# A change to a kernel

A Trainium2 kernel in raw Bass. Each change is traced through the code before it is run; then its result is given, and at the end why.

## The inputs

From the reference program:

~~~python
D_MODEL = 1024
BATCH = 1
SEQ = 2048
DEPTH = 1
CHUNK = 64
D_MIX = D_MODEL
EPS = 1e-5
NEG = -1e30
F_FLOOR = 1e-6
A_DK = 128
A_DV = 128
A_WIDTH = D_MIX // 2
A_HEADS = A_WIDTH // A_DV
A_CHUNK = 16
POOL_WINDOWS = (2, 4, 8, 16)
B_GROUPS = 4
B_WIDTH = D_MIX // 4
B_GDIM = B_WIDTH // B_GROUPS
C_WIDTH = D_MIX - A_WIDTH - B_WIDTH
C_HEAD_DIM = 64
C_Q_HEADS = C_WIDTH // C_HEAD_DIM
C_KV_HEADS = 2
C_KV_WIDTH = C_KV_HEADS * C_HEAD_DIM
WINDOW = 128
N_PREV_CHUNKS = WINDOW // CHUNK - 1
D_IN = 3 * A_WIDTH + B_WIDTH + C_WIDTH + 2 * C_KV_WIDTH + D_MIX
ALPHA = (2.0 * DEPTH) ** 0.25
BETA = (8.0 * DEPTH) ** -0.25
kernel_name = 'hybrid_hgrn2_pool_swa_sink_deepnorm'
_drawn_inputs = setup_inputs
def setup_inputs(seed: int = 0) -> dict:
    key = jax.random.key(seed)
    ks = jax.random.split(key, 12)
    f32 = jnp.float32
    x = jax.random.normal(ks[0], (BATCH, SEQ, D_MODEL), f32)
    w_in = jax.random.normal(ks[1], (DEPTH, D_MODEL, D_IN), f32) * D_MODEL ** -0.5
    b_in = 0.02 * jax.random.normal(ks[2], (DEPTH, D_IN), f32)
    lb_logits = 0.5 * jax.random.normal(ks[3], (DEPTH, A_WIDTH), f32)
    a_norm_gain = 1.0 + 0.05 * jax.random.normal(ks[4], (DEPTH, A_WIDTH), f32)
    pool_w = jax.random.normal(ks[5], (DEPTH, B_GROUPS, B_GDIM, B_GDIM), f32) * B_GDIM ** -0.5
    pool_scale = 1.0 + 0.05 * jax.random.normal(ks[6], (DEPTH, B_WIDTH), f32)
    attn_sinks = 0.5 * jax.random.normal(ks[7], (DEPTH, C_Q_HEADS), f32)
    w_out = jax.random.normal(ks[8], (DEPTH, D_MIX, D_MODEL), f32) * (D_MIX ** -0.5) * BETA
    b_out = 0.02 * jax.random.normal(ks[9], (DEPTH, D_MODEL), f32)
    ln_gain = 1.0 + 0.05 * jax.random.normal(ks[10], (DEPTH, D_MODEL), f32)
    ln_bias = 0.02 * jax.random.normal(ks[11], (DEPTH, D_MODEL), f32)
    return {'x': x, 'w_in': w_in, 'b_in': b_in, 'lb_logits': lb_logits,
            'a_norm_gain': a_norm_gain, 'pool_w': pool_w, 'pool_scale': pool_scale,
            'attn_sinks': attn_sinks, 'w_out': w_out, 'b_out': b_out,
            'ln_gain': ln_gain, 'ln_bias': ln_bias}
def setup_inputs(seed=0):
    import zlib
    import numpy as np
    out = dict(_drawn_inputs(seed))
    spreads = {}
    factors = {'b_in': 6.34,
     'a_norm_gain': 5.684,
     'pool_scale': 8.0,
     'attn_sinks': 8.0,
     'b_out': 3.5,
     'ln_bias': 2.835}
    for name, (base, spread) in spreads.items():
        noise = np.random.default_rng([zlib.crc32(name.encode()), seed]).standard_normal(out[name].shape)
        drawn = base * np.exp(spread * noise) if base else spread * noise
        out[name] = __import__('jax').numpy.asarray(drawn.astype(out[name].dtype))
    for name, factor in factors.items():
        out[name] = (out[name] * factor).astype(out[name].dtype)
    return out
~~~

## The kernel

This version passes the check below. Parts that the changes do not touch are left out, as marked.

~~~python
from contextlib import ExitStack
import numpy as np
import concourse.bass as bass
from concourse import mybir
F32 = mybir.dt.float32
F32R = mybir.dt.float32r
I32 = mybir.dt.int32
ALU = mybir.AluOpType
ACT = mybir.ActivationFunctionType
AX = mybir.AxisListType
P = 128
D = 1024
SEQ = 2048
TB = 512
BLOCKS = SEQ // TB
KT = D // P
A_HEADS, B_TILES, KV = 4, 2, 2
HD = 64
EPS = 1e-5
F_FLOOR = 1e-6
NEG = -1e30
ALPHA = 2.0 ** 0.25
SCALE = HD ** -0.5
EXP_CAP = 2.0 ** 60
POOL_WINDOWS = (2, 4, 8, 16)
PAD = 16
CHUNK = 128
CHUNKS = TB // CHUNK
PAIRS = TB // P
LEVELS = (8, 16, 32, 64)
IN_UNITS = 26
OUT_UNITS = 8
UNITS = IN_UNITS + OUT_UNITS
XP = KT // 2
ROWS = TB // P
U_CQ, U_CK, U_CV, U_B = 0, 2, 3, 4
U_HEAD = (6, 10, 14, 18)
U_LOGITS = 5
U_GATE = (9, 13, 17, 21, 22, 23, 24, 25)
CHAINS = tuple(sorted(U_GATE + U_HEAD + tuple(u + 1 for u in U_HEAD)))
M_C, M_B, M_A = 0, 2, 4
PR_BIN, PR_LB, PR_GAIN, PR_PSC, PR_SINK = 0, 26, 30, 34, 36
PR_N = 40
K_ID, K_MEAN, K_R16, K_R128, K_PEN, K_CORR, K_WINV, K_MASK = 0, 128, 256, 768, 1280, 1408, 1440, 1442
K_N = K_MASK + 128 + 4 * 64
def column_order():
    a, b, c, kv = 512, 256, 256, 128
    q0, f0, i0 = 0, a, 2 * a
    u0 = 3 * a
    c0 = u0 + b
    k0, v0, z0 = c0 + c, c0 + c + kv, c0 + c + 2 * kv
    def heads(base, g):
        return np.concatenate([base + (j * 2 + g) * HD + np.arange(HD) for j in range(KV)])
    tiles = [heads(c0, 0), heads(c0, 1), k0 + np.arange(P), v0 + np.arange(P)]
    tiles += [u0 + t * P + np.arange(P) for t in range(B_TILES)]
    tiles += [None] * (IN_UNITS - len(tiles))
    for h, u in enumerate(U_HEAD):
        tiles[u:u + 3] = [base + h * P + np.arange(P) for base in (f0, q0, i0)]
    for u, m in zip(U_GATE, mixing_order()):
        tiles[u] = z0 + m
    return tiles
def mixing_order():
    tiles = [2 * 256 + 256 + np.concatenate([(j * 2 + g) * HD + np.arange(HD) for j in range(KV)]) for g in range(2)]
    tiles += [512 + t * P + np.arange(P) for t in range(B_TILES)]
    return tiles + [h * P + np.arange(P) for h in range(A_HEADS)]
def constants():
    k = np.zeros((P, K_N), np.float32)
    t = np.arange(TB)
    k[:, K_ID:K_ID + P] = np.eye(P)
    k[:, K_MEAN:K_MEAN + P] = 1.0 / P
    k[:, K_R16:K_R16 + TB] = t % 16 != 0
    k[:, K_R128:K_R128 + TB] = t % CHUNK != 0
    k[0:HD, K_PEN:K_PEN + HD] = NEG
    for g, w in enumerate(POOL_WINDOWS):
        rows = slice((g % 2) * HD, (g % 2) * HD + HD)
        k[rows, K_CORR + (g // 2) * PAD:K_CORR + (g // 2 + 1) * PAD] = w / np.minimum(np.arange(PAD) + 1, w)
        k[rows, K_WINV + g // 2] = 1.0 / w
    s, tt = np.arange(P)[:, None], np.arange(P)[None, :]
    k[:, K_MASK:K_MASK + P] = (s // 8 == tt // 8) & (s <= tt)
    for n, lv in enumerate(LEVELS):
        upper = (tt // lv % 2 == 1)[0]
        m = (s // (2 * lv) == tt // (2 * lv)) & (s // lv % 2 == 0)
        k[:, K_MASK + P + 64 * n:K_MASK + P + 64 * (n + 1)] = m[:, upper]
    return k
def schedule():
    table = [([], []) for _ in range(UNITS)]
    MID, AFTER = 0, 1
    def put(n, half, *step):
        table[n][half].append(step)
    for h, u in enumerate(U_HEAD):
        for c in range(CHUNKS):
            put(u + 5 + c, MID, "chunk_out", h, c)
            put(u + 4 + c, MID if c else AFTER, "chunk_scores", h, c)
        put(u + 8, AFTER, "norm", h)
    put(4, AFTER, "v_turn", 0)
    put(5, MID, "v_turn", 1)
    for p in range(PAIRS):
        put(7 + p, AFTER, "attend", p)
    for p in range(PAIRS):
        put(U_LOGITS + 1 + p, MID, "normalise", p)
        put(U_LOGITS + 2 + p, MID, "p_turn", p)
    for p in range(PAIRS):
        put(U_LOGITS + p, AFTER, "logits", p)
    for t in range(B_TILES):
        put(6 + t, AFTER, "windows", t)
        put(8 + t, MID, "pool_mix", t)
    for c, u in enumerate(CHAINS):
        put(u + 1, MID, "sigmoid", c)
        put(u + (2 if u in (U_GATE[0], U_GATE[-1]) else 1), MID, "use_sigmoid", c)
    for h, u in enumerate(U_HEAD):
        put(u + 1, AFTER, "log_decay", h)
        put(u + 2, MID, "differences", h)
        put(u + 2, AFTER, "exponentials", h)
        put(u + 3, MID, "products", h)
    for s in range(ROWS):
        put(25 + s, AFTER, "residual", s)
    put(IN_UNITS + 3, AFTER, "take_rows", 0)
    return table
def unit_bank(n):
    return n if n < 4 else n % 2
def w_slot(u):
    u %= UNITS
    return 1 if u == UNITS - 1 else u % 3
HEAD_PIECES = [("w", 0), ("w", 1), ("w", 2)]
SPLITS = [[("w", n + 3)] for n in range(IN_UNITS)]
SPLITS += [[("x", XP + j), ("w", IN_UNITS + 3 + j)] for j in range(XP)]
SPLITS += [[], [("w", 33)], [("w", 34)], [("w", 35), ("w", 36)]]
BODY_PIECES = [p for after in SPLITS for p in after]
AHEAD_LOADS = 2
PER = {
    "unit_done": UNITS, "w_hi": UNITS, "w_lo": UNITS, "x_hi": XP, "x_lo": XP,
    "proj_taken": IN_UNITS, "e_ready": 16, "d_ready": 16, "sig_ready": 16, "sig_used": 8,
    "floored": A_HEADS, "logf_ready": A_HEADS, "diff_ready": 6 * A_HEADS, "exp_ready": 6 * A_HEADS,
    "prep_done": A_HEADS, "turned": 16, "scores_done": 16, "turn_taken": 16, "scores_taken": 16,
    "chunk_done": 16, "o_taken": 16, "state_ready": 16, "mean_done": A_HEADS, "mean_taken": A_HEADS,
    "inv_ready": A_HEADS, "norm_done": A_HEADS,
    "v_turned": 2, "v_taken": 2, "logits_done": PAIRS, "max_ready": PAIRS, "p_exp": PAIRS, "p_ready": PAIRS,
    "p_turned": PAIRS, "pt_taken": PAIRS, "attend_done": PAIRS, "attend_taken": PAIRS, "carry_done": 1,
    "pooled": B_TILES, "pool_done": B_TILES, "pool_taken": B_TILES,
    "mix_ready": KT, "x_in": 16 * ROWS, "y_taken": 2 * ROWS,
    "var_ready": 2, "rstd_ready": 2, "nmr_ready": 1, "normed": 2, "scaled": 2, "pool_row": 2, "dve_row": 2,
    "out_landed": 16 * ROWS,
}
AHEAD = ("y_taken", "out_landed")
def trunk_kernel(nc, xt, xr, w, params, consts, pool_w, b_out, ln_gain, ln_bias, out):
    S_TABLE = schedule()
    with ExitStack() as ctx:
        def sb(name, shape, dt=F32):
            return ctx.enter_context(nc.sbuf_tensor(name, shape, dt))
        def bank(n):
            return ctx.enter_context(nc.psum_tensor(f"bank{n}", [P, 512], F32))
        sem = {name: ctx.enter_context(nc.semaphore(name)) for name in PER}
        raw_in = [ctx.enter_context(nc.semaphore(f"raw_in{i}")) for i in range(2)]
        first_x_in = [ctx.enter_context(nc.semaphore(f"first_x_in{j}")) for j in range(XP)]
        params_in = ctx.enter_context(nc.semaphore("params_in"))
        consts_in = ctx.enter_context(nc.semaphore("consts_in"))
        rest_in = ctx.enter_context(nc.semaphore("rest_in"))
        dve_ready = ctx.enter_context(nc.semaphore("dve_setup"))
        act_ready = ctx.enter_context(nc.semaphore("act_setup"))
        dve_step = ctx.enter_context(nc.semaphore("dve_step"))
        act_step = ctx.enter_context(nc.semaphore("act_step"))
        banks = [bank(n) for n in range(8)]
        raw = [sb(f"raw{i}", [P, 1024]) for i in range(2)]
        w_hi = [sb(f"w_hi{i}", [P, 1024], F32R) for i in range(3)]
        w_lo = [sb(f"w_lo{i}", [P, 1024], F32R) for i in range(3)]
        xt_hi = sb("xt_hi", [P, KT, TB], F32R)
        xt_lo = sb("xt_lo", [P, KT, TB], F32R)
        mix_hi = sb("mix_hi", [P, KT, TB], F32R)
        mix_lo = sb("mix_lo", [P, KT, TB], F32R)
        mixed = sb("mixed", [P, KT, TB])
        par = sb("par", [P, PR_N])
        nbin = sb("nbin", [P, IN_UNITS])
        kc = sb("kc", [P, K_N])
        pw = sb("pw", [P, B_TILES, P])
        bout = sb("bout", [P, D])
        gain = sb("gain", [P, D])
        beta = sb("beta", [P, D])
        lb = sb("lb", [P, A_HEADS])
        lb_tmp = sb("lb_tmp", [P, 3, A_HEADS])
        one_lb = sb("one_lb", [P, A_HEADS])
        nsink = sb("nsink", [P, 4])
        eps = sb("eps", [P, 1])
        ident = kc[:, K_ID:K_ID + P]
        mean_w = kc[:, K_MEAN:K_MEAN + P]
        masks = kc[:, K_MASK:K_N].bitcast(I32)
        lin = [sb(f"lin{i}", [P, TB]) for i in range(2)]
        sig = [sb(f"sig{i}", [P, TB]) for i in range(2)]
        q = sb("q", [P, TB])
        k = sb("k", [P, TB])
        logf = sb("logf", [P, TB])
        b16 = sb("b16", [P, TB])
        b128 = logf
        heads = [sb(f"heads{i}", [P, 10, TB]) for i in range(2)]
        N_Q8, N_K8, N_L, N_QIN, N_KEND, N_EIN, N_V = 0, 1, 2, 6, 7, 8, 9
        state = sb("state", [P, A_HEADS, P])
        kv_nat = [sb(f"kv_nat{i}", [P, 2 * P]) for i in range(2)]
        sct = [sb(f"sct{i}", [P, P]) for i in range(2)]
        osq = [sb(f"osq{i}", [P, TB]) for i in range(2)]
        kt_ = sb("kt_", [P, HD + TB])
        vt_ = sb("vt_", [P, HD + TB])
        qt = [heads[1][:, i, :] for i in range(2)]
        v_win = [heads[1][:, 2 + i, :] for i in range(2)]
        prob = [heads[1][:, 4 + i, :] for i in range(2)]
        pt = heads[1][:, 6, :]
        cmax = sb("cmax", [P, 2, 4])
        nm = sb("nm", [P, 2, 4])
        es = sb("es", [P, 2, 4])
        den = sb("den", [P, 2, 4])
        rden = sb("rden", [P, 2, 4])
        ub = sb("ub", [P, B_TILES, PAD + TB])
        spare = heads[1][:, 7:10, :].rearrange("p a t -> p (a t)")
        win = [spare[:, i * (PAD + TB):(i + 1) * (PAD + TB)] for i in range(2)]
        pooled = osq
        rows = heads[0][:, 0:8, :].rearrange("p (s h) t -> p s (h t)", s=ROWS)
        stats = sb("stats", [P, ROWS, 2, 6])
        mv = sb("mv", [P, ROWS, 2])
        rstd = sb("rstd", [P, ROWS])
        nmr = sb("nmr", [P, ROWS])
        def nth(b, name, n):
            return b * PER[name] + (n + (PER[name] if name in AHEAD else 0))
        def nth_before(b, name, n):
            return b * PER[name] + n
        def used_event(n):
            if n in U_GATE:
                return "mix_ready", U_GATE.index(n) + 1
            return "sig_used", 1 + [u for u in CHAINS if u not in U_GATE].index(n)
        block = ctx.enter_context(nc.Block())
        @block.sync
        def _(sp):
            pieces = HEAD_PIECES + BODY_PIECES + BODY_PIECES[:AHEAD_LOADS]
            def load(b, i):
                kind, n = pieces[i]
                if i >= 2:
                    k2, n2 = pieces[i - 2]
                    if b is None:
                        sp.wait_ge(sem[f"{k2}_lo"], n2 + 1)
                    else:
                        if i - 2 >= len(HEAD_PIECES) + len(BODY_PIECES):
                            n2 += PER[f"{k2}_lo"]
                        sp.wait_ge(sem[f"{k2}_lo"], nth(b, f"{k2}_lo", n2 + 1))
                src = w[n % UNITS] if kind == "w" else xt[b + 1, n - XP]
                sp.dma_start(raw[i % 2][:], src).then_inc(raw_in[i % 2], 16)
            load(None, 0)
            for j in range(XP):
                sp.dma_start(mixed[:, 2 * j:2 * j + 2, :], xt[0, j].rearrange("p (a t) -> p a t", a=2)).then_inc(first_x_in[j], 16)
            load(None, 1)
            sp.dma_start(par[:], params).then_inc(params_in, 16)
            load(None, 2)
            sp.dma_start(kc[:], consts).then_inc(consts_in, 16)
            for i in range(len(HEAD_PIECES), len(HEAD_PIECES) + AHEAD_LOADS):
                load(None, i)
            with sp.Fori(0, BLOCKS) as b:
                for i in range(len(HEAD_PIECES) + AHEAD_LOADS, len(pieces)):
                    load(b, i)
                    if pieces[i] == ("w", 26):
                        sp.wait_ge(sem["chunk_done"], nth(b, "chunk_done", 12))
                        sp.wait_ge(sem["out_landed"], nth_before(b, "out_landed", 16 * ROWS))
                    if pieces[i] in (("w", 26), ("w", 27)):
                        for s in range(2 * pieces[i][1] - 52, 2 * pieces[i][1] - 50):
                            sp.dma_start(rows[:, s, :], xr[b, s]).then_inc(sem["x_in"], 16)
                for i in range(2):
                    sp.wait_ge(sem["pool_row"], nth(b, "pool_row", i + 1))
                    sp.dma_start(out[b, i], rows[:, i, :]).then_inc(sem["out_landed"], 16)
                    sp.wait_ge(sem["dve_row"], nth(b, "dve_row", i + 1))
                    sp.dma_start(out[b, 2 + i], rows[:, 2 + i, :]).then_inc(sem["out_landed"], 16)
            sp.wait_ge(sem["out_landed"], PER["out_landed"] * (BLOCKS + 1))
            total = len(HEAD_PIECES) + AHEAD_LOADS + BLOCKS * len(BODY_PIECES)
            for i in range(2):
                sp.wait_ge(raw_in[i], 16 * ((total + 1 - i) // 2))
        @block.gpsimd
        def _(pool):
            pool.sem_inc(sem["out_landed"], PER["out_landed"])
            pool.wait_ge(rest_in, 16 * 7)
            with pool.Fori(0, BLOCKS) as b:
                for s in range(2):
                    pool.wait_ge(sem["scaled"], nth(b, "scaled", s + 1))
                    nc.gpsimd.tensor_tensor(rows[:, s, :], rows[:, s, :], beta[:], ALU.add).then_inc(sem["pool_row"], 1)
        @block.tensor
        def _(pe):
            def project(b, n, mid):
                o = banks[unit_bank(n)]
                ws = w_slot(n)
                pe.wait_ge(sem["w_lo"], nth(b, "w_lo", n + 1))
                if n < 4:
                    pe.wait_ge(sem["y_taken"], nth_before(b, "y_taken", n + 1))
                else:
                    pe.wait_ge(sem["proj_taken"], nth(b, "proj_taken", n - 3 if n < 6 else n - 1))
                for kt in range(KT):
                    if n == 0 and kt % 2 == 0:
                        pe.wait_ge(sem["x_lo"], nth(b, "x_lo", kt // 2 + 1))
                    if kt == KT // 2:
                        mid()
                    if kt == KT - 1 and 0 < n - U_LOGITS < PAIRS:
                        pe.wait_ge(sem["p_exp"], nth(b, "p_exp", n - U_LOGITS))
                    c = slice(kt * P, kt * P + P)
                    for step, (wx, xx) in enumerate(((w_hi, xt_hi), (w_hi, xt_lo), (w_lo, xt_hi))):
                        mm = nc.tensor.matmul(o[:], wx[ws][:, c], xx[:, kt, :],
                                              start=(kt == 0 and step == 0), stop=(kt == KT - 1 and step == 2))
                mm.then_inc(sem["unit_done"], 1)
            def project_out(b, n, mid):
                half, kp = divmod(n - IN_UNITS, 4)
                ws = w_slot(n)
                pe.wait_ge(sem["w_lo"], nth(b, "w_lo", n + 1))
                pe.wait_ge(sem["mix_ready"], nth(b, "mix_ready", 2 * kp + 2))
                if half == 1 and kp == 0:
                    pe.wait_ge(sem["o_taken"], nth(b, "o_taken", 16))
                    pe.wait_ge(sem["state_ready"], nth(b, "state_ready", 16))
                    pe.wait_ge(sem["mean_taken"], nth(b, "mean_taken", A_HEADS))
                    pe.wait_ge(sem["p_exp"], nth(b, "p_exp", PAIRS))
                for j in range(2):
                    if j == 1:
                        mid()
                    for s in range(ROWS):
                        if n == IN_UNITS and j == 0:
                            if s < 2:
                                pe.wait_ge(sem["proj_taken"], nth(b, "proj_taken", IN_UNITS - 1 + s))
                            elif s == 2:
                                pe.wait_ge(sem["scores_taken"], nth(b, "scores_taken", 16))
                            else:
                                pe.wait_ge(sem["turn_taken"], nth(b, "turn_taken", 16))
                        for step, (mx, wx) in enumerate(((mix_hi, w_hi), (mix_hi, w_lo), (mix_lo, w_hi))):
                            mm = nc.tensor.matmul(banks[4 * half + s][:], mx[:, 2 * kp + j, s * P:s * P + P],
                                                  wx[ws][:, j * 512:j * 512 + 512],
                                                  start=(kp == 0 and j == 0 and step == 0),
                                                  stop=(kp == 3 and j == 1 and step == 2))
                mm.then_inc(sem["unit_done"], 1)
            def v_turn(b, e):
                if e == 0:
                    pe.wait_ge(sem["proj_taken"], nth(b, "proj_taken", U_CV + 1))
                    pe.wait_ge(dve_ready, 2)
                    pe.wait_ge(consts_in, 16)
                    pe.wait_ge(sem["y_taken"], nth_before(b, "y_taken", 2 * ROWS))
                for p in range(PAIRS):
                    mm = nc.tensor.transpose(banks[2 + e][:, p * P:p * P + P], vt_[:, p * P + e * HD:p * P + e * HD + P], ident)
                mm.then_inc(sem["v_turned"], 1)
            def logits(b, p):
                for j in range(KV):
                    r = slice(j * HD, j * HD + HD)
                    for e in range(2):
                        at = p * P + e * HD
                        for g in range(2):
                            mm = nc.tensor.matmul(banks[6 + j][e * HD:e * HD + HD, g * P:g * P + P],
                                                  qt[g][r, at:at + HD], kt_[r, at:at + P], start=True, stop=True)
                mm.then_inc(sem["logits_done"], 1)
            def p_turn(b, p):
                pe.wait_ge(sem["p_ready"], nth(b, "p_ready", p + 1))
                if p:
                    pe.wait_ge(sem["pt_taken"], nth(b, "pt_taken", p))
                for h in range(4):
                    mm = nc.tensor.transpose(banks[4][:, h * P:h * P + P], prob[p % 2][:, h * P:h * P + P], ident)
                mm.then_inc(sem["p_turned"], 1)
            def attend(b, p):
                pe.wait_ge(sem["pt_taken"], nth(b, "pt_taken", p + 1))
                if p == 0:
                    pe.wait_ge(sem["v_taken"], nth(b, "v_taken", 2))
                else:
                    pe.wait_ge(sem["attend_taken"], nth(b, "attend_taken", p))
                pv = pt.rearrange("k (j g e t) -> k j g e t", j=2, g=2, e=2)
                ov = banks[5][:, 0:2 * P].rearrange("d (g e t) -> d g e t", g=2, e=2)
                for j in range(KV):
                    r = slice(j * HD, j * HD + HD)
                    for e in range(2):
                        mm = nc.tensor.matmul(ov[r, :, e, :], v_win[e][:, p * P + j * HD:p * P + j * HD + HD],
                                              pv[:, j, :, e, :], start=True, stop=True)
                mm.then_inc(sem["attend_done"], 1)
            def pool_mix(b, t):
                pe.wait_ge(rest_in, 16 * 7)
                pe.wait_ge(sem["pooled"], nth(b, "pooled", t + 1))
                pe.wait_ge(sem["v_taken"], nth(b, "v_taken", t + 1))
                nc.tensor.matmul(banks[2 + t][:], pw[:, t, :], pooled[t][:], start=True, stop=True).then_inc(sem["pool_done"], 1)
            def chunk_scores(b, h, c):
                i = h * CHUNKS + c
                hb = heads[h % 2]
                t = slice(c * CHUNK, c * CHUNK + CHUNK)
                if c == 0:
                    pe.wait_ge(sem["prep_done"], nth(b, "prep_done", h + 1))
                    pe.wait_ge(sem["proj_taken"], nth(b, "proj_taken", U_HEAD[h] + 3))
                if i == 0:
                    pe.wait_ge(sem["pool_taken"], nth(b, "pool_taken", B_TILES))
                else:
                    pe.wait_ge(sem["turn_taken"], nth(b, "turn_taken", i))
                nc.tensor.transpose(banks[3][:, 0:P], hb[:, N_KEND, t], ident)
                nc.tensor.transpose(banks[3][:, P:2 * P], hb[:, N_V, t], ident).then_inc(sem["turned"], 1)
                if i:
                    pe.wait_ge(sem["scores_taken"], nth(b, "scores_taken", i))
                nc.tensor.matmul(banks[2][:, 0:P], hb[:, N_K8, t], hb[:, N_Q8, t], start=True, stop=True)
                for n, lv in enumerate(LEVELS):
                    upper = hb[:, N_L + n, t].rearrange("d (g two t) -> d g two t", two=2, t=lv)[:, :, 1, :]
                    mm = nc.tensor.matmul(banks[2][:, P + 64 * n:P + 64 * n + 64], hb[:, N_L + n, t], upper, start=True, stop=True)
                mm.then_inc(sem["scores_done"], 1)
            def chunk_out(b, h, c):
                i = h * CHUNKS + c
                hb = heads[h % 2]
                t = slice(c * CHUNK, c * CHUNK + CHUNK)
                pe.wait_ge(sem["turn_taken"], nth(b, "turn_taken", i + 1))
                pe.wait_ge(sem["scores_taken"], nth(b, "scores_taken", i + 1))
                if i == 0:
                    pe.wait_ge(sem["attend_taken"], nth(b, "attend_taken", PAIRS))
                else:
                    pe.wait_ge(sem["state_ready"], nth(b, "state_ready", i))
                    pe.wait_ge(sem["o_taken"], nth(b, "o_taken", i))
                kn, vn = kv_nat[i % 2][:, 0:P], kv_nat[i % 2][:, P:2 * P]
                nc.tensor.matmul(banks[5][:, 0:P], kn, vn, start=True, stop=True)
                nc.tensor.matmul(banks[4][:, 0:P], vn, sct[i % 2][:], start=True, stop=False)
                nc.tensor.matmul(banks[4][:, 0:P], state[:, h, :], hb[:, N_QIN, t], start=False, stop=True).then_inc(sem["chunk_done"], 1)
            def norm(b, h):
                pe.wait_ge(sem["o_taken"], nth(b, "o_taken", h * CHUNKS + CHUNKS))
                if h:
                    pe.wait_ge(sem["mean_taken"], nth(b, "mean_taken", h))
                nc.tensor.matmul(banks[6][:], mean_w, osq[h % 2][:], start=True, stop=True).then_inc(sem["mean_done"], 1)
            steps = {"v_turn": v_turn, "logits": logits, "p_turn": p_turn, "attend": attend, "pool_mix": pool_mix,
                     "chunk_scores": chunk_scores, "chunk_out": chunk_out, "norm": norm}
            def run(b, todo):
                for name, *at in todo:
                    if name in steps:
                        steps[name](b, *at)
            with pe.Fori(0, BLOCKS) as b:
                for n in range(UNITS):
                    (project if n < IN_UNITS else project_out)(b, n, lambda: run(b, S_TABLE[n][0]))
                    run(b, S_TABLE[n][1])
        @block.scalar
        def _(act):
            own = [0]
            def counted():
                own[0] += 1
                return 1
            act.preload_act_table_set("natural_log_exp_and_others")
            def high_x(j, src):
                j %= XP
                nc.scalar.activation(xt_hi[:, 2 * j:2 * j + 2, :], src, ACT.Copy).then_inc(sem["x_hi"], 1)
            def high_w(u, src):
                nc.scalar.activation(w_hi[w_slot(u)][:], src[:], ACT.Copy).then_inc(sem["w_hi"], 1)
            landed_count = [0, 0]
            def split_high(b, i, kind, n):
                landed_count[i % 2] += 1
                if b is None:
                    act.wait_ge(raw_in[i % 2], 16 * landed_count[i % 2])
                else:
                    act.wait_ge(raw_in[i % 2], b * (8 * len(BODY_PIECES)) + 16 * landed_count[i % 2])
                if kind == "x":
                    high_x(n, raw[i % 2][:].rearrange("p (a t) -> p a t", a=2))
                else:
                    high_w(n, raw[i % 2])
            split_high(None, 0, *HEAD_PIECES[0])
# ... lines 445 to 447 left out
            for i in (1, 2):
                split_high(None, i, *HEAD_PIECES[i])
            act.wait_ge(dve_ready, 1)
            for g in range(4):
                r = slice((g % 2) * HD, (g % 2) * HD + HD)
# ... lines 453 to 455 left out
            nc.scalar.activation(lb_tmp[:, 1, :], lb_tmp[:, 0, :], ACT.Exp).then_inc(act_ready, 1)
            act.wait_ge(dve_ready, 2)
            act.wait_ge(params_in, 16)
            def bias(n):
                return par[:, PR_BIN + n:PR_BIN + n + 1]
            def take_unit(b, n):
                src = banks[unit_bank(n)][:]
                if n in CHAINS:
                    c = CHAINS.index(n)
                    if c >= 2:
                        name, count = used_event(CHAINS[c - 2])
                        act.wait_ge(sem[name], nth(b, name, count))
                    if n not in U_HEAD:
                        nc.scalar.activation(lin[c % 2][:], src, ACT.Identity, bias=bias(n))
                    nc.scalar.activation(sig[c % 2][:], src, ACT.Exp, bias=nbin[:, n:n + 1], scale=-1.0).then_inc(sem["proj_taken"], 1)
                    return
                if n < U_CK:
                    dst = qt[n - U_CQ]
                elif n == U_CK:
                    dst = kt_[:, HD:HD + TB]
                elif n == U_CV:
                    dst = vt_[:, HD:HD + TB]
                elif n < U_HEAD[0]:
                    dst = ub[:, n - U_B, PAD:PAD + TB]
                else:
                    h = U_HEAD.index(n - 2)
                    dst = heads[h % 2][:, N_V, :]
                    if h == 1:
                        act.wait_ge(sem["attend_done"], nth(b, "attend_done", PAIRS))
                    elif h >= 2:
                        act.wait_ge(sem["chunk_done"], nth(b, "chunk_done", 4 * (h - 1)))
                nc.scalar.activation(dst, src, ACT.Identity, bias=bias(n)).then_inc(sem["proj_taken"], 1)
            def sigmoid(b, c):
                act.wait_ge(sem["d_ready"], nth(b, "d_ready", c + 1))
                nc.scalar.activation(sig[c % 2][:], sig[c % 2][:], ACT.Ln).then_inc(act_step, counted())
                act.wait_ge(act_step, own[0])
                nc.scalar.activation(sig[c % 2][:], sig[c % 2][:], ACT.Exp, scale=-1.0).then_inc(sem["sig_ready"], 1)
            def v_turn(b, e):
                act.wait_ge(sem["v_turned"], nth(b, "v_turned", e + 1))
                nc.scalar.activation(v_win[e], banks[2 + e][:], ACT.Copy).then_inc(sem["v_taken"], 1)
            def logits(b, p):
                act.wait_ge(sem["max_ready"], nth(b, "max_ready", p + 1))
                for h in range(4):
                    j, g = divmod(h, 2)
                    nc.scalar.activation(prob[p % 2][:, h * P:h * P + P], banks[6 + j][:, g * P:g * P + P], ACT.Exp,
                                         bias=nm[:, p % 2, h:h + 1], scale=SCALE, accum_out=den[:, p % 2, h:h + 1])
                ins = nc.scalar.activation(es[:, p % 2, :], es[:, p % 2, :], ACT.Exp)
                ins.then_inc(sem["p_exp"], 1)
            def p_turn(b, p):
                act.wait_ge(sem["p_turned"], nth(b, "p_turned", p + 1))
                if p:
                    act.wait_ge(sem["attend_done"], nth(b, "attend_done", p))
                nc.scalar.activation(pt, banks[4][:], ACT.Copy).then_inc(sem["pt_taken"], 1)
            def attend(b, p):
                act.wait_ge(sem["attend_done"], nth(b, "attend_done", p + 1))
                nc.scalar.activation(mixed[:, M_C:M_C + 2, p * P:p * P + P], banks[5][:, 0:2 * P].rearrange("d (g t) -> d g t", g=2),
                                     ACT.Copy).then_inc(sem["attend_taken"], 1)
                if p == PAIRS - 1:
                    for buf in (kt_, vt_):
                        ins = nc.scalar.activation(buf[:, 0:HD], buf[:, TB:TB + HD], ACT.Copy)
                    ins.then_inc(sem["carry_done"], 1)
            def pool_mix(b, t):
                act.wait_ge(sem["pool_done"], nth(b, "pool_done", t + 1))
                nc.scalar.activation(mixed[:, M_B + t, :], banks[2 + t][:], ACT.Copy,
                                     scale=par[:, PR_PSC + t:PR_PSC + t + 1]).then_inc(sem["pool_taken"], 1)
            def log_decay(b, h):
                act.wait_ge(sem["floored"], nth(b, "floored", h + 1))
                nc.scalar.activation(logf[:], logf[:], ACT.Ln).then_inc(sem["logf_ready"], 1)
            def exponentials(b, h):
# ... lines 525 to 529 left out
                nc.scalar.activation(hb[:, N_K8, :], hb[:, N_K8, :], ACT.Exp, scale=-1.0).then_inc(sem["exp_ready"], 1)
                for n, lv in enumerate(LEVELS):
                    act.wait_ge(sem["diff_ready"], nth(b, "diff_ready", base + 2 + n))
                    v = hb[:, N_L + n, :].rearrange("d (g two t) -> d g two t", two=2, t=lv)
                    up = b16[:].rearrange("d (g two t) -> d g two t", two=2, t=lv) if lv == 16 else v
                    nc.scalar.activation(v[:, :, 0, :], v[:, :, 0, :], ACT.Exp, scale=-1.0)
                    nc.scalar.activation(v[:, :, 1, :], up[:, :, 1, :], ACT.Exp).then_inc(sem["exp_ready"], 1)
                act.wait_ge(sem["diff_ready"], nth(b, "diff_ready", base + 6))
                nc.scalar.activation(hb[:, N_KEND, :], hb[:, N_KEND, :], ACT.Exp, scale=-1.0).then_inc(sem["exp_ready"], 1)
            def chunk_scores(b, h, c):
                i = h * CHUNKS + c
                act.wait_ge(sem["turned"], nth(b, "turned", i + 1))
                if i >= 2:
                    act.wait_ge(sem["chunk_done"], nth(b, "chunk_done", i - 1))
                nc.scalar.activation(kv_nat[i % 2][:], banks[3][:, 0:2 * P], ACT.Copy).then_inc(sem["turn_taken"], 1)
            def chunk_out(b, h, c):
                i = h * CHUNKS + c
                t = slice(c * CHUNK, c * CHUNK + CHUNK)
                act.wait_ge(sem["chunk_done"], nth(b, "chunk_done", i + 1))
                if h >= 2 and c == 0:
                    act.wait_ge(sem["mean_done"], nth(b, "mean_done", h - 1))
                    act.wait_ge(sem["norm_done"], nth(b, "norm_done", h - 1))
                nc.scalar.activation(mixed[:, M_A + h, t], banks[4][:, 0:P], ACT.Copy)
                nc.scalar.activation(osq[h % 2][:, t], banks[4][:, 0:P], ACT.Square).then_inc(sem["o_taken"], 1)
            def norm(b, h):
                act.wait_ge(sem["mean_done"], nth(b, "mean_done", h + 1))
                nc.scalar.activation(osq[h % 2][:], banks[6][:], ACT.Ln, bias=eps[:]).then_inc(sem["mean_taken"], 1)
                act.wait_ge(sem["mean_taken"], nth(b, "mean_taken", h + 1))
                nc.scalar.activation(osq[h % 2][:], osq[h % 2][:], ACT.Exp, scale=-0.5).then_inc(sem["inv_ready"], 1)
            steps = {"v_turn": v_turn, "logits": logits, "p_turn": p_turn, "attend": attend, "pool_mix": pool_mix, "sigmoid": sigmoid,
                     "log_decay": log_decay, "exponentials": exponentials, "chunk_scores": chunk_scores, "chunk_out": chunk_out, "norm": norm}
            def run(b, todo):
                for name, *at in todo:
                    if name in steps:
                        steps[name](b, *at)
# ... lines 565 to 568 left out
                    act.wait_ge(sem["unit_done"], nth(b, "unit_done", n + 1))
# ... lines 570 to 589 left out
        def _(dve):
            own = [0]
            def counted():
                own[0] += 1
                return 1
            dve.sem_inc(sem["y_taken"], PER["y_taken"])
            for buf in (pw, state, sct[0], sct[1], kt_, vt_, ub):
                nc.vector.memset(buf[:], 0.0).then_inc(dve_step, counted())
            nc.vector.memset(eps[:], EPS).then_inc(dve_step, counted())
            def split_low(b, i, kind, n):
                if b is None:
                    dve.wait_ge(sem[f"{kind}_hi"], n + 1)
                else:
                    dve.wait_ge(sem[f"{kind}_hi"], nth(b, f"{kind}_hi", n + 1))
                if kind == "w":
                    nc.vector.tensor_tensor(w_lo[w_slot(n)][:], raw[i % 2][:], w_hi[w_slot(n)][:].bitcast(F32), ALU.subtract).then_inc(sem["w_lo"], 1)
                else:
                    low_x(n % XP, raw[i % 2][:].rearrange("p (a t) -> p a t", a=2))
            def low_x(j, src):
                pair = slice(2 * j, 2 * j + 2)
                nc.vector.tensor_tensor(xt_lo[:, pair, :], src, xt_hi[:, pair, :].bitcast(F32), ALU.subtract).then_inc(sem["x_lo"], 1)
# ... lines 611 to 617 left out
            logit = par[:, PR_LB:PR_LB + A_HEADS]
            nc.vector.tensor_tensor(lb_tmp[:, 0, :], logit, logit, ALU.subtract).then_inc(dve_ready, 1)
            split_low(None, 2, *HEAD_PIECES[2])
            nc.vector.tensor_scalar(nbin[:], par[:, PR_BIN:PR_BIN + IN_UNITS], -1.0, None, ALU.mult).then_inc(dve_step, counted())
# ... lines 622 to 630 left out
            dve.wait_ge(dve_step, own[0])
            nc.vector.tensor_scalar(one_lb[:], lb[:], -1.0, 1.0, ALU.mult, ALU.add).then_inc(dve_ready, 1)
            dve.wait_ge(dve_ready, 2)
            dve.sem_clear(dve_step)
            own[0] = 0
            def start_sigmoid(b, c):
                dve.wait_ge(sem["proj_taken"], nth(b, "proj_taken", CHAINS[c] + 1))
                nc.vector.tensor_scalar(sig[c % 2][:], sig[c % 2][:], EXP_CAP, 1.0, ALU.min, ALU.add).then_inc(sem["d_ready"], 1)
            def use_sigmoid(b, c):
                n = CHAINS[c]
                dve.wait_ge(sem["sig_ready"], nth(b, "sig_ready", c + 1))
                s, x = sig[c % 2][:], lin[c % 2][:]
                if n in U_GATE:
                    m = U_GATE.index(n)
                    if m < M_B:
                        dve.wait_ge(sem["attend_taken"], nth(b, "attend_taken", PAIRS))
# ... lines 647 to 655 left out
                    return
                if n in U_HEAD:
                    h = U_HEAD.index(n)
                    nc.vector.tensor_scalar(s, s, one_lb[:, h:h + 1], lb[:, h:h + 1], ALU.mult, ALU.add).then_inc(dve_step, counted())
                    dve.wait_ge(dve_step, own[0])
                    nc.vector.tensor_scalar(logf[:], s, F_FLOOR, None, ALU.max).then_inc(sem["floored"], 1)
                    nc.vector.tensor_scalar(k[:], s, -1.0, 1.0, ALU.mult, ALU.add).then_inc(sem["sig_used"], 1)
                else:
                    nc.vector.tensor_tensor(q[:], x, s, ALU.mult).then_inc(sem["sig_used"], 1)
            def windows(b, t):
                dve.wait_ge(sem["proj_taken"], nth(b, "proj_taken", U_B + t + 1))
                n = PAD + TB
                lo_, hi_ = slice(0, HD), slice(HD, P)
# ... lines 669 to 671 left out
                dve.wait_ge(dve_step, own[0])
                r = hi_ if t == 0 else slice(0, P)
                nc.vector.tensor_tensor(c[r, 3:n], a[r, 3:n], a[r, 1:n - 2], ALU.add).then_inc(dve_step, counted())
                dve.wait_ge(dve_step, own[0])
# ... lines 676 to 693 left out
            def logits(b, p):
                dve.wait_ge(sem["logits_done"], nth(b, "logits_done", p + 1))
                if p == 0:
                    dve.wait_ge(consts_in, 16)
                    for j in range(KV):
                        v = banks[6 + j][:, 0:2 * P].rearrange("q (g s) -> q g s", g=2)
# ... lines 700 to 710 left out
            def normalise(b, p):
                dve.wait_ge(sem["p_exp"], nth(b, "p_exp", p + 1))
                nc.vector.tensor_tensor(den[:, p % 2, :], den[:, p % 2, :], es[:, p % 2, :], ALU.add).then_inc(dve_step, counted())
                dve.wait_ge(dve_step, own[0])
                nc.vector.reciprocal(rden[:, p % 2, :], den[:, p % 2, :]).then_inc(dve_step, counted())
                dve.wait_ge(dve_step, own[0])
                v = prob[p % 2].rearrange("q (h s) -> q h s", h=4)
                nc.vector.tensor_tensor(v, v, rden[:, p % 2, :].unsqueeze(2).broadcast_to([P, 4, P]), ALU.mult).then_inc(sem["p_ready"], 1)
            def differences(b, h):
                hb = heads[h % 2]
                dve.wait_ge(sem["logf_ready"], nth(b, "logf_ready", h + 1))
                if h == 0:
                    dve.wait_ge(sem["out_landed"], nth_before(b, "out_landed", 16 * ROWS))
                if h == 1:
                    dve.wait_ge(sem["attend_done"], nth(b, "attend_done", PAIRS))
# ... lines 726 to 731 left out
                def minus(dst, src, seg, at, n=None):
                    n = n or seg
                    v = src[:].rearrange("d (g t) -> d g t", t=seg)
                    return nc.vector.tensor_tensor(dst.rearrange("d (g t) -> d g t", t=seg)[:, :, 0:n], v[:, :, 0:n],
                                                   v[:, :, at:at + 1].broadcast_to([P, TB // seg, n]), ALU.subtract)
                minus(hb[:, N_K8, :], b16, 8, 3).then_inc(sem["diff_ready"], 1)
                for n, lv in enumerate(LEVELS):
                    minus(hb[:, N_L + n, :], b16 if lv <= 16 else b128, 2 * lv, lv - 1,
                          lv if lv == 16 else None).then_inc(sem["diff_ready"], 1)
                minus(hb[:, N_KEND, :], b128, CHUNK, CHUNK - 1).then_inc(sem["diff_ready"], 1)
            def products(b, h):
# ... lines 743 to 747 left out
                nc.vector.tensor_tensor(hb[:, N_QIN, :], hb[:, N_EIN, :], q[:], ALU.mult).then_inc(dve_step, counted())
                for n, lv in enumerate(LEVELS):
                    dve.wait_ge(sem["exp_ready"], nth(b, "exp_ready", base + 2 + n))
                    for half, src in enumerate((k, q)):
                        v = hb[:, N_L + n, :].rearrange("d (g two t) -> d g two t", two=2, t=lv)[:, :, half, :]
                        sv = src[:].rearrange("d (g two t) -> d g two t", two=2, t=lv)[:, :, half, :]
# ... lines 754 to 756 left out
            def chunk_scores(b, h, c):
# ... lines 758 to 764 left out
                dve.wait_ge(dve_step, own[0])
                for n, lv in enumerate(LEVELS[:-1]):
                    cols = slice(P + 64 * n, P + 64 * n + 64)
                    dst = sct[i % 2][:].rearrange("s (g two t) -> s g two t", two=2, t=lv)[:, :, 1, :]
# ... lines 769 to 774 left out
            def chunk_out(b, h, c):
                i = h * CHUNKS + c
                dve.wait_ge(sem["chunk_done"], nth(b, "chunk_done", i + 1))
                last = c * CHUNK + CHUNK - 1
                nc.vector.scalar_tensor_tensor(out=state[:, h, :], in0=state[:, h, :], scalar=heads[h % 2][:, N_EIN, last:last + 1],
                                               in1=banks[5][:, 0:P], op0=ALU.mult, op1=ALU.add).then_inc(sem["state_ready"], 1)
            def norm(b, h):
                dve.wait_ge(sem["inv_ready"], nth(b, "inv_ready", h + 1))
                m = mixed[:, M_A + h, :]
                nc.vector.scalar_tensor_tensor(out=m, in0=m, scalar=par[:, PR_GAIN + h:PR_GAIN + h + 1], in1=osq[h % 2][:],
                                               op0=ALU.mult, op1=ALU.mult).then_inc(sem["norm_done"], 1)
            def residual(b, s):
                dve.wait_ge(rest_in, 16 * 7)
                dve.wait_ge(sem["x_in"], nth(b, "x_in", 16 * ROWS))
                nc.vector.scalar_tensor_tensor(out=rows[:, s, :], in0=rows[:, s, :], scalar=ALPHA, in1=bout[:],
                                                    op0=ALU.mult, op1=ALU.add).then_inc(dve_step, counted())
            def take_two(b, half, s0):
                cols = slice(512 * half, 512 * half + 512)
                for s in (s0, s0 + 1):
                    r = rows[:, s, cols]
                    nc.vector.tensor_tensor(r, banks[4 * half + s][:], r, ALU.add).then_inc(sem["y_taken"], 1)
                for s in (s0, s0 + 1):
                    dve.wait_ge(sem["y_taken"], nth(b, "y_taken", 4 * half + s + 1))
                    nc.vector.bn_stats(stats[:, s, half, :], rows[:, s, cols]).then_inc(dve_step, counted())
            def take_rows(b, half):
                dve.wait_ge(sem["unit_done"], nth(b, "unit_done", IN_UNITS + 4))
                dve.wait_ge(dve_step, own[0])
                for s in (0, 2):
                    take_two(b, half, s)
            def moments(s0):
                two = slice(s0, s0 + 2)
                dve.wait_ge(dve_step, own[0])
                for s in (s0, s0 + 1):
                    nc.vector.bn_aggr(mv[:, s, :], stats[:, s, :, :].rearrange("p a c -> p (a c)")).then_inc(dve_step, counted())
                dve.wait_ge(dve_step, own[0])
                nc.vector.tensor_scalar(nmr[:, two], mv[:, two, 0], -1.0, None, ALU.mult).then_inc(sem["var_ready"], 1)
            def last_rows(b):
                dve.wait_ge(sem["unit_done"], nth(b, "unit_done", UNITS))
# ... lines 813 to 822 left out
                for s in (2, 3):
# ... lines 824 to 828 left out
                    nc.vector.scalar_tensor_tensor(out=rows[:, s, :], in0=rows[:, s, :], scalar=rstd[:, s:s + 1], in1=beta[:],
                                                   op0=ALU.mult, op1=ALU.add).then_inc(sem["dve_row"], 1)
            steps = {"windows": windows, "logits": logits, "normalise": normalise, "differences": differences, "products": products,
                     "use_sigmoid": use_sigmoid, "chunk_scores": chunk_scores, "chunk_out": chunk_out, "norm": norm,
                     "residual": residual, "take_rows": take_rows}
            def run(b, todo):
                for name, *at in todo:
                    if name in steps:
                        steps[name](b, *at)
# ... lines 838 to 850 left out
def kernel(x, w_in, b_in, lb_logits, a_norm_gain, pool_w, pool_scale, attn_sinks, w_out, b_out, ln_gain, ln_bias):
# ... lines 852 to 855 left out
    xt = np.concatenate([xt, xt[:1]])
    xr = x.reshape(BLOCKS, ROWS, P, D)
    cols = column_order()
    w_units = [w_in[:, c].reshape(KT, P, P).transpose(1, 0, 2).reshape(P, KT * P) for c in cols]
    wo = w_out[np.concatenate(mixing_order())].reshape(4, 2, P, 2, 512)
    w_units += [wo[kp, :, :, half].transpose(1, 0, 2).reshape(P, 1024) for half in range(2) for kp in range(4)]
# ... lines 862 to 873 left out
    args = [nc.dram_tensor(name, a.shape, mybir.dt.from_np(a.dtype), kind="ExternalInput").ap() for name, a in arrays.items()]
    out = nc.dram_tensor("out", (BLOCKS, ROWS, P, D), F32, kind="ExternalOutput").ap()
# ... lines 876 to 879 left out
~~~

## The check

Each version is built for the chip and then run in the instruction-level simulator with its race detector on. The run must end, and the outputs must be finite and agree with the reference within bounds. A version can fail by a data race, a semaphore race, a deadlock, NaN or inf, wrong values, a read of memory that it has not written, or a refusal by the build. The simulator fills memory that was never written with NaN and refuses most reads of bytes that still belong to an earlier tile. The race detector takes semaphore waits and drains, with what follows from them, as order. Queue order serves between TensorE's matmuls and transposes, except in the row-tile case below; on another engine it does not order a compute instruction's write after an earlier compute instruction's read, whatever the distance. It also counts as data races, when nothing orders them, two engines on one PSUM bank and 32-partition quadrant, reads included; two matmuls from different row tiles of one tiling mode into one bank and quadrant; and two Pool instructions in which different Q7 cores both read or both write the same 16 partitions, the cores being counted from each operand's start partition. A wait on an engine's compute instruction covers its earlier compute instructions. Most reads of SBUF or PSUM bytes last written under another tensor's name are refused, padding included.

## Change 1, to the kernel above

~~~diff
--- before.py
+++ after.py
@@ -35,7 +35,7 @@
 ROWS = TB // P
 U_CQ, U_CK, U_CV, U_B = 0, 2, 3, 4
 U_HEAD = (6, 10, 14, 18)
-U_LOGITS = 5
+U_LOGITS = 3
 U_GATE = (9, 13, 17, 21, 22, 23, 24, 25)
 CHAINS = tuple(sorted(U_GATE + U_HEAD + tuple(u + 1 for u in U_HEAD)))
 M_C, M_B, M_A = 0, 2, 4
@@ -92,21 +92,21 @@
             put(u + 5 + c, MID, "chunk_out", h, c)
             put(u + 4 + c, MID if c else AFTER, "chunk_scores", h, c)
         put(u + 8, AFTER, "norm", h)
-    put(4, AFTER, "v_turn", 0)
-    put(5, MID, "v_turn", 1)
+    put(U_CV + 1, MID, "v_turn", 0)
+    put(U_CV + 1, AFTER, "v_turn", 1)
     for p in range(PAIRS):
-        put(7 + p, AFTER, "attend", p)
+        put(U_LOGITS + 2 + p, AFTER, "attend", p)
     for p in range(PAIRS):
         put(U_LOGITS + 1 + p, MID, "normalise", p)
         put(U_LOGITS + 2 + p, MID, "p_turn", p)
     for p in range(PAIRS):
         put(U_LOGITS + p, AFTER, "logits", p)
     for t in range(B_TILES):
-        put(6 + t, AFTER, "windows", t)
-        put(8 + t, MID, "pool_mix", t)
+        put(U_B + 1 + t, MID, "windows", t)
+        put(U_B + 3 + t, MID, "pool_mix", t)
     for c, u in enumerate(CHAINS):
         put(u + 1, MID, "sigmoid", c)
-        put(u + (2 if u in (U_GATE[0], U_GATE[-1]) else 1), MID, "use_sigmoid", c)
+        put(u + (2 if u == U_GATE[-1] else 1), MID, "use_sigmoid", c)
     for h, u in enumerate(U_HEAD):
         put(u + 1, AFTER, "log_decay", h)
         put(u + 2, MID, "differences", h)
~~~

### Trace

1. The diff, in order.
 - `U_LOGITS` goes from 5 to 3. It moves `logits` (PE writes banks 6 and 7, reads `qt`, `kt_`), `normalise`, `p_turn` (bank 4), and the `p_exp` wait in `project`.
 - `v_turn` 0 moves from unit 4 AFTER to unit 4 MID, and `v_turn` 1 from 5 MID to 4 AFTER (banks 2 and 3, `vt_`, `v_win`).
 - `attend` moves from 7+p to 5+p, AFTER (bank 5, `pt`, `mixed`).
 - `windows` moves from 6+t AFTER to 5+t MID; `pool_mix` from 8+t MID to 7+t MID (banks 2 and 3, `ub`, `win`, `pooled`).
 - `use_sigmoid` of unit 9 moves from unit 11 MID to unit 10 MID.

2. New PE order in a block. Nothing for PE sits in units 0 to 2. Unit 3 AFTER: `logits(0)`. Unit 4 MID: `v_turn(0)`. Unit 4 AFTER: `v_turn(1)`, `logits(1)`. Unit 5 MID: `p_turn(0)`. Unit 5 AFTER: `attend(0)`, `logits(2)`. Unit 6 is similar. Unit 7 MID: `p_turn(2)`, `pool_mix(0)`. Unit 8 MID: `p_turn(3)`, `pool_mix(1)`; unit 8 AFTER: `attend(3)`. The old order had `v_turn(0)` at unit 4 AFTER and `logits(0)` at unit 5 AFTER.

3. `logits(0)`: what orders its operands? It reads `qt[g][r, at:at + HD]` and `kt_[r, at:at + P]`. ACT's `take_unit` writes them: `qt[0]` from unit 0, `qt[1]` from unit 1, `kt_[:, HD:HD + TB]` from unit 2, each through `nc.scalar.activation(dst, src, ACT.Identity, bias=bias(n)).then_inc(sem["proj_taken"], 1)`. For p=0, e=0 the read covers `kt_` columns 0 to 127, so columns 64 to 127 come from this block's unit 2. The body of `logits` on PE has no wait at all.
 In the old order, `v_turn(0)` came first on PE with `pe.wait_ge(sem["proj_taken"], nth(b, "proj_taken", U_CV + 1))`, that is 4 in block 0. That covered units 0 to 3.
 In the new order that wait is at unit 4 MID, after `logits(0)`.

4. Does another PE wait before `logits(0)` cover the ACT writes? `project(n)` for n = 0 to 3 waits `w_lo` at n+1 and, because `n < 4`, `y_taken` through `nth_before`; the `proj_taken` branch starts at n = 4. Unit 0 also waits `x_lo` up to 4. The `p_exp` wait needs `0 < n - 3 < 4`, so units 4 to 6 only. So only `w_lo` can carry anything about this block's ACT work.
 `project(3)` waits for `w_lo` 4 in block 0. The head gives weights 0, 1 and 2; number 4 is weight 3, the piece in `SPLITS[0]`. DVE's `split_low` waits `w_hi` 4, an ACT increment tied to unit 0. The loop that places the splits is among the omitted lines, but the table indexes weight 3 with unit 0. At best this covers `take_unit` of unit 0, hence `qt[0]`.
 `take_unit(2)` is later on ACT, after its `unit_done` 3 wait. The increment for weight 3 therefore says nothing about `kt_`. Weight 5, the piece of unit 2, is first awaited by `project(5)`. `qt[1]` from unit 1 is in the same position, since weight 4 is first awaited by `project(4)`.

5. Does `project(3)` itself give order? Its 24 matmuls on bank 3 take time, so ACT probably finishes taking units 1 and 2 meanwhile, and the values may come out right. That is timing. The Trainium skill's architecture page states that the engines run in parallel and synchronize only through semaphores, so PE's queue order does not bind ACT's write. No edge runs from `take_unit(2)` on ACT to `logits(0)` on PE: an unordered write and read of `kt_`, in every block.

6. Banks 6 and 7 in a later block: does `logits(0)` overwrite a previous block's output rows? `take_two` reads banks 4 to 7 on DVE for half 1 and increments `y_taken`. The wait for all 8 was also in `v_turn(0)`; `project(3)` waits for only 4 of the previous block. A DVE increment of `w_lo` in the new block may cover the earlier DVE reads by program order, but `last_rows` and the loop are partly omitted, so this is left open.

7. The other `logits`: `logits(1)` at unit 4 AFTER follows `v_turn(0)` and its `proj_taken` 4, so `qt` and `kt_` are covered. `project(4)` awaits `p_exp` 1 at its last kt, so banks 6 and 7 have been read by ACT. These close. Only p = 0 is exposed.

8. `v_turn` at unit 4 MID: bank 2 held unit 2, bank 3 held unit 3; `proj_taken` 4 means ACT has read both, and `vt_` is written. `consts_in` is awaited there for `ident`. Closed. ACT can serve this wait without `project(4)` ending: `take_unit(3)` needs only `unit_done` 4.

9. `p_turn` and `attend`: `p_turn(0)` waits `p_ready` 1, and ACT's and DVE's parts follow from `logits_done` 1, issued at unit 3. `attend(0)` waits `pt_taken` 1 and `v_taken` 2; `v_turn(1)` is at unit 4, earlier on PE. No cycle appears. `attend(3)` at unit 8 gives `attend_taken` 4, needed by `use_sigmoid` of unit 9 at unit 10 MID: satisfiable.

10. `windows(0)` at unit 5 MID waits `proj_taken` 5, which is unit 4. `pool_mix(0)` waits `pooled` 1 and `v_taken` 1 before writing bank 2, and `chunk_scores` for head 0, first at unit 10, waits `pool_taken` 2. The inner lines of `windows` are partly omitted; what is printed holds.

11. Weighing. The fault met first, on every schedule, is `logits(0)`: the PE reads of `kt_` (and `qt[1]`) lost their `proj_taken` wait because it moved behind them in `v_turn(0)`. A detector that accepts only semaphore order should report it in the first block, whether or not the numbers are right. The banks 6 and 7 question is secondary. Stale or unwritten values are possible only on an unlucky schedule. The forecast is a data race.

Verdict before the run: it fails with a data race (chance of passing: 4 in 100).

### Result

The version failed with a data race.

~~~text
RaceCondition: Single-core race (core 0)
READ(kt_) without proper synchronization with prior op WRITE(kt_) which is Activation instruction #20, but this READ is only synchronized with Activation instructions through #17.
Prior Instruction I-1837 : ACT Activation wait:S[unit_done]>=R[Activation_tmp_1834] out=[dt.float32@kt__set+64:[[576, 128], [1, 512]]] in=[dt.float32@bank2_set:[[512, 128], [1, 512]], dt.float32@par_set+2:[[40, 128], [1, 1]], 1, 0] func=ActivationFunctionType.Identity  update:S[proj_taken]++1
Current Instruction I-460 :  PE Matmult out=[dt.float32@bank6_set:[[512, 64], [1, 128]]] in=[dt.float32@kt__set:[[576, 64], [1, 128]], dt.float32@heads1_set:[[5120, 64], [1, 64]]] start_tensor_calc=True stop_tensor_calc=True tile_size=(64, 64) tile_position=(0, 0) 
~~~

## Trying a fix

Step 3 found it: the message's ACT #20 writes kt_ columns 64 to 575, and PE I-460 reads from column 0, covered only through #17. PE needs proj_taken 3 before logits(0). Step 6's previous-block y_taken wait also moved behind it; both belong there.

~~~diff
--- before.py
+++ after.py
@@ -335,4 +335,7 @@
                 mm.then_inc(sem["v_turned"], 1)
             def logits(b, p):
+                if p == 0:
+                    pe.wait_ge(sem["proj_taken"], nth(b, "proj_taken", U_CK + 1))
+                    pe.wait_ge(sem["y_taken"], nth_before(b, "y_taken", 2 * ROWS))
                 for j in range(KV):
                     r = slice(j * HD, j * HD + HD)
~~~

Count 3 of proj_taken covers both qt writes and kt_, and needs only units 0 to 2, already issued by PE, so no cycle is expected. The y_taken wait covers the previous output reads of banks 6 and 7 and likely comes from the end of the previous block. The remaining risk is an ordering in the moved windows, pool or gate steps whose lines are left out; a pass is likely. Chance of passing: 83 in 100.

The patched version passed the check.

The run confirms that the race is gone and that the moved steps pass under the check; the patched version was not run on a chip. The patch cures the fault and keeps every move of the change. The two waits were not tested apart, so the need for the `y_taken` wait is not proven. `v_turn(0)` still repeats it after `logits(0)`, where it could be dropped. That this wait is met at the end of the previous block rests on left-out lines.

## Why change 1 failed

The rule that decides the case is the check's own: between two engines only semaphore waits, drains and what follows from them count as order. The Trainium skill's architecture page agrees: engines synchronize only through semaphores, and unsynced access is a real hazard. Before the change, `v_turn(0)` stood ahead of `logits(0)` on PE and its `proj_taken` wait for `U_CV + 1` protected the operands. A chip could read old `kt_` columns (not run).

The trace in hindsight. The forecast of a data race was right. Steps 3 and 4 decided it, and both hold. The message confirms `kt_` as the pair; `qt[1]` is exposed by the same reasoning, but the message does not name it.

Step 4 rested in part on the omitted split loop, and step 5's remark that ACT probably finishes first is a guess. Step 6 stays open: `project(3)` does wait for only 4 of the previous block's 8 `y_taken`, and whether `w_lo` covers the other reads depends on left-out lines. The patched version waits for all 8 before `logits(0)`, which closes the question for that version without answering it for the failing one. Steps 8 to 10 found no fault, and the patched version passes with those placements as they were.

To carry over. When a step is moved earlier in an engine's program past another step's waits, list the waits it no longer follows. Check that each operand's writer, and each earlier reader or writer of what the step overwrites, is still ordered before the new position, by a remaining wait or by what follows from one.
